# Staging the transposed router weights in a second arena slot, and loading the router biases later

A Trainium2 kernel in raw Bass, reviewed for correctness before it was run.

## The reference

~~~python
import math
import jax, jax.numpy as jnp
from jax import lax
import numpy as np
D_MODEL = 2048
BATCH = 1
SEQ = 256
DEPTH = 1
CHUNK = 64
MIX_WIDTH = D_MODEL
CONV_CH = MIX_WIDTH // 2
SSM_CH = MIX_WIDTH - CONV_CH
CONV_WIDTH = 31
SSM_GROUP_WIDTH = 16
SSM_GROUPS = SSM_CH // SSM_GROUP_WIDTH
SSM_STATE = 64
IN_COLS = 2 * CONV_CH + 2 * SSM_CH
N_GROUPS = 4
EXPERTS_PER_GROUP = 8
TOP_K = 2
D_EXPERT = 512
EPS = 1e-6
kernel_name = 'hymba_conformer_s5_hmoe_trunk'
def rms_norm(x, g):
    xf = x.astype(jnp.float32)
    y = xf * lax.rsqrt(jnp.mean(xf * xf, axis=-1, keepdims=True) + EPS)
    return (y * g.astype(jnp.float32)).astype(x.dtype)
def layer_norm(x, g, b):
    xf = x.astype(jnp.float32)
    mu = jnp.mean(xf, axis=-1, keepdims=True)
    var = jnp.mean(jnp.square(xf - mu), axis=-1, keepdims=True)
    y = (xf - mu) * lax.rsqrt(var + EPS)
    return (y * g.astype(jnp.float32) + b.astype(jnp.float32)).astype(x.dtype)
def modulate(h, shift, scale):
    return h * (1.0 + scale[:, None, :]) + shift[:, None, :]
def conformer_conv(val, gate, dw_w, dw_b, ln_g, ln_b):
    z = val * jax.nn.sigmoid(gate)
    z = lax.conv_general_dilated(
        z, dw_w[:, None, :].astype(z.dtype), window_strides=(1,),
        padding=[(CONV_WIDTH - 1, 0)],
        dimension_numbers=('NWC', 'WIO', 'NWC'),
        feature_group_count=CONV_CH) + dw_b
    z = layer_norm(z, ln_g, ln_b)
    return jax.nn.silu(z)
def s5_ssm(u, gate, a_re, a_im, b_re, b_im, c_re, c_im, d_skip, log_dt):
    dtype = u.dtype
    bsz, seq, _ = u.shape
    f32 = jnp.float32
    uf = u.astype(f32).reshape(bsz, seq, SSM_GROUPS, SSM_GROUP_WIDTH)
    dt = jnp.exp(log_dt.astype(f32))[:, None]
    lr, li = a_re.astype(f32), a_im.astype(f32)
    mag = jnp.exp(lr * dt)
    ang = li * dt
    abar_re, abar_im = mag * jnp.cos(ang), mag * jnp.sin(ang)
    den = lr * lr + li * li
    nr, ni = abar_re - 1.0, abar_im
    f_re = (nr * lr + ni * li) / den
    f_im = (ni * lr - nr * li) / den
    br, bi = b_re.astype(f32), b_im.astype(f32)
    bb_re = f_re[..., None] * br - f_im[..., None] * bi
    bb_im = f_re[..., None] * bi + f_im[..., None] * br
    bu_re = jnp.einsum('blgh,gph->blgp', uf, bb_re)
    bu_im = jnp.einsum('blgh,gph->blgp', uf, bb_im)
    a_seq_re = jnp.broadcast_to(abar_re, (1, seq, SSM_GROUPS, SSM_STATE))
    a_seq_im = jnp.broadcast_to(abar_im, (1, seq, SSM_GROUPS, SSM_STATE))
    def combine(e1, e2):
        a1r, a1i, b1r, b1i = e1
        a2r, a2i, b2r, b2i = e2
        ar = a1r * a2r - a1i * a2i
        ai = a1r * a2i + a1i * a2r
        brr = a2r * b1r - a2i * b1i + b2r
        bii = a2r * b1i + a2i * b1r + b2i
        return (ar, ai, brr, bii)
    _, _, s_re, s_im = lax.associative_scan(combine, (a_seq_re, a_seq_im, bu_re, bu_im), axis=1)
    y = (jnp.einsum('blgp,ghp->blgh', s_re, c_re.astype(f32))
         - jnp.einsum('blgp,ghp->blgh', s_im, c_im.astype(f32)))
    y = y + uf * d_skip.astype(f32).reshape(SSM_GROUPS, SSM_GROUP_WIDTH)
    y = y.reshape(bsz, seq, SSM_CH)
    return (jax.nn.gelu(y) * jax.nn.sigmoid(gate.astype(f32))).astype(dtype)
def hier_moe(h, rg_w, rg_b, re_w, re_b, w_gate, w_up, w_down):
    bsz, seq, d = h.shape
    f32 = jnp.float32
    t = h.reshape(bsz * seq, d)
    g_logits = (t @ rg_w + rg_b).astype(f32)
    g_prob = jax.nn.softmax(g_logits, axis=-1)
    g_idx = jnp.argmax(g_logits, axis=-1)
    g_w = jnp.take_along_axis(g_prob, g_idx[:, None], axis=-1)
    e_logits = (jnp.einsum('td,gde->tge', t, re_w) + re_b).astype(f32)
    e_sel = jnp.take_along_axis(e_logits, g_idx[:, None, None], axis=1)[:, 0]
    top_v, top_i = lax.top_k(e_sel, TOP_K)
    top_w = jax.nn.softmax(top_v, axis=-1) * g_w
    e_w = jnp.sum(jax.nn.one_hot(top_i, EXPERTS_PER_GROUP, dtype=f32) * top_w[..., None], axis=1)
    comb = (jax.nn.one_hot(g_idx, N_GROUPS, dtype=f32)[:, :, None] * e_w[:, None, :]).astype(t.dtype)
    y = jnp.zeros_like(t)
    for g in range(N_GROUPS):
        a = jnp.einsum('td,edf->tef', t, w_gate[g])
        u = jnp.einsum('td,edf->tef', t, w_up[g])
        hm = jax.nn.silu(a) * u * comb[:, g, :, None]
        y = y + jnp.einsum('tef,efd->td', hm, w_down[g])
    return y.reshape(bsz, seq, d)
def setup_inputs(seed: int = 0) -> dict:
    key = jax.random.key(seed)
    ks = jax.random.split(key, 32)
    f32 = jnp.float32
    L, D = DEPTH, D_MODEL
    nrm = lambda k, shape, s: jax.random.normal(k, shape, f32) * s
    gain = lambda k, shape: 1.0 + 0.02 * jax.random.normal(k, shape, f32)
    n_idx = jnp.arange(SSM_STATE, dtype=f32)
    a_re = -0.5 + 0.01 * jax.random.normal(ks[10], (L, SSM_GROUPS, SSM_STATE), f32)
    a_im = math.pi * n_idx + 0.01 * jax.random.normal(ks[11], (L, SSM_GROUPS, SSM_STATE), f32)
    log_dt = jax.random.uniform(ks[18], (L, SSM_GROUPS), f32, math.log(1e-3), math.log(1e-1))
    return {
        'x': jax.random.normal(ks[0], (BATCH, SEQ, D), f32),
        'c': jax.random.normal(ks[1], (BATCH, D), f32),
        'w_ada': nrm(ks[2], (L, D, 6 * D), 0.5 * D ** -0.5),
        'b_ada': nrm(ks[3], (L, 6 * D), 0.02),
        'norm1_g': gain(ks[4], (L, D)),
        'w_in': nrm(ks[5], (L, D, IN_COLS), D ** -0.5),
        'conv_w': nrm(ks[6], (L, CONV_WIDTH, CONV_CH), CONV_WIDTH ** -0.5),
        'conv_b': nrm(ks[7], (L, CONV_CH), 0.02),
        'conv_ln_g': gain(ks[8], (L, CONV_CH)),
        'conv_ln_b': nrm(ks[9], (L, CONV_CH), 0.02),
        'ssm_a_re': a_re,
        'ssm_a_im': a_im,
        'ssm_b_re': nrm(ks[12], (L, SSM_GROUPS, SSM_STATE, SSM_GROUP_WIDTH), (2 * SSM_GROUP_WIDTH) ** -0.5),
        'ssm_b_im': nrm(ks[13], (L, SSM_GROUPS, SSM_STATE, SSM_GROUP_WIDTH), (2 * SSM_GROUP_WIDTH) ** -0.5),
        'ssm_c_re': nrm(ks[14], (L, SSM_GROUPS, SSM_GROUP_WIDTH, SSM_STATE), (2 * SSM_STATE) ** -0.5),
        'ssm_c_im': nrm(ks[15], (L, SSM_GROUPS, SSM_GROUP_WIDTH, SSM_STATE), (2 * SSM_STATE) ** -0.5),
        'ssm_d': nrm(ks[16], (L, SSM_CH), 1.0),
        'ssm_log_dt': log_dt,
        'out_norm_conv_g': gain(ks[17], (L, CONV_CH)),
        'out_norm_ssm_g': gain(ks[19], (L, SSM_CH)),
        'w_out': nrm(ks[20], (L, MIX_WIDTH, D), MIX_WIDTH ** -0.5),
        'norm2_g': gain(ks[21], (L, D)),
        'router_group_w': nrm(ks[22], (L, D, N_GROUPS), D ** -0.5),
        'router_group_b': nrm(ks[23], (L, N_GROUPS), 0.01),
        'router_expert_w': nrm(ks[24], (L, N_GROUPS, D, EXPERTS_PER_GROUP), D ** -0.5),
        'router_expert_b': nrm(ks[25], (L, N_GROUPS, EXPERTS_PER_GROUP), 0.01),
        'exp_w_gate': nrm(ks[26], (L, N_GROUPS, EXPERTS_PER_GROUP, D, D_EXPERT), D ** -0.5),
        'exp_w_up': nrm(ks[27], (L, N_GROUPS, EXPERTS_PER_GROUP, D, D_EXPERT), D ** -0.5),
        'exp_w_down': nrm(ks[28], (L, N_GROUPS, EXPERTS_PER_GROUP, D_EXPERT, D), D_EXPERT ** -0.5),
        'final_norm_g': gain(ks[29], (D,)),
    }
def reference(x, c, w_ada, b_ada, norm1_g, w_in, conv_w, conv_b, conv_ln_g, conv_ln_b,
              ssm_a_re, ssm_a_im, ssm_b_re, ssm_b_im, ssm_c_re, ssm_c_im, ssm_d, ssm_log_dt,
              out_norm_conv_g, out_norm_ssm_g, w_out, norm2_g,
              router_group_w, router_group_b, router_expert_w, router_expert_b,
              exp_w_gate, exp_w_up, exp_w_down, final_norm_g):
    c_act = jax.nn.silu(c)
    for l in range(DEPTH):
        mod = c_act @ w_ada[l] + b_ada[l]
        shift1, scale1, gate1, shift2, scale2, gate2 = jnp.split(mod, 6, axis=-1)
        h = modulate(rms_norm(x, norm1_g[l]), shift1, scale1)
        p = h @ w_in[l]
        o = 0
        conv_val = p[..., o:o + CONV_CH]; o += CONV_CH
        conv_gate = p[..., o:o + CONV_CH]; o += CONV_CH
        ssm_in = p[..., o:o + SSM_CH]; o += SSM_CH
        ssm_gate = p[..., o:o + SSM_CH]
        y_conv = conformer_conv(conv_val, conv_gate, conv_w[l], conv_b[l], conv_ln_g[l], conv_ln_b[l])
        y_ssm = s5_ssm(ssm_in, ssm_gate, ssm_a_re[l], ssm_a_im[l], ssm_b_re[l], ssm_b_im[l],
                       ssm_c_re[l], ssm_c_im[l], ssm_d[l], ssm_log_dt[l])
        y = jnp.concatenate([rms_norm(y_conv, out_norm_conv_g[l]),
                             rms_norm(y_ssm, out_norm_ssm_g[l])], axis=-1) @ w_out[l]
        x = x + gate1[:, None, :] * y
        h = modulate(rms_norm(x, norm2_g[l]), shift2, scale2)
        y = hier_moe(h, router_group_w[l], router_group_b[l], router_expert_w[l], router_expert_b[l],
                     exp_w_gate[l], exp_w_up[l], exp_w_down[l])
        x = x + gate2[:, None, :] * y
    return rms_norm(x, final_norm_g)
_drawn_inputs = setup_inputs
def setup_inputs(seed=0):
    import zlib
    import numpy as np
    out = dict(_drawn_inputs(seed))
    spreads = {}
    factors = {'norm1_g': 4.998,
     'conv_b': 4.071,
     'conv_ln_g': 5.516,
     'conv_ln_b': 8.0,
     'ssm_a_re': 64.0,
     'ssm_a_im': 3.22,
     'ssm_b_re': 16.407,
     'ssm_b_im': 24.891,
     'ssm_c_re': 4.102,
     'ssm_c_im': 3.747,
     'ssm_log_dt': 3.367,
     'out_norm_conv_g': 6.849,
     'out_norm_ssm_g': 5.464,
     'norm2_g': 3.822,
     'router_group_b': 7.467,
     'router_expert_b': 6.633,
     'final_norm_g': 8.095}
    for name, (base, spread) in spreads.items():
        noise = np.random.default_rng([zlib.crc32(name.encode()), seed]).standard_normal(out[name].shape)
        drawn = base * np.exp(spread * noise) if base else spread * noise
        out[name] = __import__('jax').numpy.asarray(drawn.astype(out[name].dtype))
    for name, factor in factors.items():
        out[name] = (out[name] * factor).astype(out[name].dtype)
    return out
~~~

## The kernel before

This version failed with a data race:

~~~text
RaceCondition: Single-core race (core 0)
WRITE(arena) without proper synchronization with prior op WRITE(arena) which is Pool instruction #13, but this WRITE is only synchronized with Pool instructions through #4. The current op is SDMA packets on HWDGE queue of Activation (qActDynamicHW) engines 0,1,2,3,4,5,6,7,8,9,10,11,12,13,14,15 (#24 on engine 0).
Prior Instruction I-4454 :  PL Memset out=[dt.float32@arena_set+29184:[[31232, 128], [1, 2048]]] mode=Const constant=0  update:S[b_blocks_zeroed]++1
Current Instruction I-3929 : ACT DMACopy out=[dt.float32@arena_set+30848:[[31232, 128], [1, 4]]] in=[dt.float32@in_router_group_b_set:[[0, 128], [1, 4]]] queue=qActDynamicHW mode=Copy oob_is_err=True cce_op=AluOpType.bypass single_packet=False ant_dge_precooked=True  update:S[router_weights_landed]+=16
~~~

Parts that the change does not touch are left out, as marked.

~~~python
import math
from contextlib import ExitStack
import concourse.bass as bass
from concourse import mybir
ALU = mybir.AluOpType
ACT = mybir.ActivationFunctionType
AX = mybir.AxisListType
F32 = mybir.dt.float32
I32 = mybir.dt.int32
U32 = mybir.dt.uint32
P = 128
D = 2048
T = 256
TT = T // P
KD = D // P
CH = 1024
CT_ = CH // P
TAPS = 31
PAD = TAPS - 1
G, HG, S = 64, 16, 64
PAIRS = G // 2
QUADS = PAIRS // 4
HALF = T // 2
NG, NE, F = 4, 8, 512
EXP = NG * NE
SLOTS = 64
BE = 4
NB = EXP // BE
JOBS = (T // SLOTS) * NB
N = 512
EPS = 1e-6
MAGIC = 1.5 * 2.0 ** 23
TWO_PI_DOWN = 6.283185
PI_DOWN = 3.1415925
# ... lines 35 to 37 left out
RING = 12
UNIT = 2048
A_UNITS, B_UNITS, C_UNITS, D_UNITS = 36, 92, 16, 48
# ... lines 41 to 53 left out
D_BASE = A_UNITS + B_UNITS + C_UNITS
D_USES = [13 if s < 8 else 10 for s in range(RING)]
CHUNKS = [(2048, "u"), (1024, "gate"), (0, "value"), (1536, "gate"), (512, "value"), (2560, "u"),
          (3072, "out_gate"), (3584, "out_gate")]
FIRST_TILE = [0, 0, 0, 4, 4, 4, 0, 4]
U_CHUNKS, VALUE_CHUNKS = (0, 5), (2, 4)
ADA_PARTS = [2, 3, 4, 5]
DRIVE_AT = [4, 5, 7, 8, 24, 26, 28, 30]
READ_AT = [7, 8, 10, 11, 28, 30, 32, 34]
SUM_AT = [25, 27, 29]
SIDE_STEPS = 35
# ... lines 65 to 70 left out
def trunk(nc, a, out):
    ctx = ExitStack()
    with ctx:
        def sb(name, shape, dt=F32):
            return ctx.enter_context(nc.sbuf_tensor(name, shape, dt))
        def sem(name):
            return ctx.enter_context(nc.semaphore(name))
        ring = sb("ring", [P, RING, UNIT])
        KB = 256
# ... lines 80 to 155 left out
            words = math.prod(shape)
            v = arena[0:parts, place[0]:place[0] + words]
            place[0] += words
            if dt_ != F32:
                v = v.bitcast(dt_)
            if len(shape) == 2:
                v = v.rearrange("p (a b) -> p a b", a=shape[0])
            if len(shape) == 3:
                v = v.rearrange("p (a b c) -> p a b c", a=shape[0], b=shape[1])
            return v
        before = small([P])
        ones = small([P])
        lgT = small([T], parts=NG + EXP)
        sel = small([TT, 3, EXP])
        comb = small([TT, EXP])
        assert place[0] <= 98 * KB
        place = [int(92 * KB)]
        lg = small([TT, NG + EXP])
        gp = small([TT, 8])
        top = small([TT, 8])
        topi = small([TT, 8], U32)
        etop = small([TT, 8])
        etopi = small([TT, 8], U32)
        rt = small([TT, 16])
        rank = small([TT, EXP])
        rankc = small([TT, BE])
        counts = small([EXP])
        assert place[0] <= 94 * KB
        wst = at(16, P * (NG + EXP), KD)
        wr = at(118, KD * (NG + EXP)).rearrange("p (k e) -> p k e", k=KD)
        wrb = at(61, KD * (NG + EXP)).rearrange("p (k e) -> p k e", k=KD)
        rbias = at(120.5, NG + EXP)
        ab_rows = at(116.5, P, 2 * KD)
        ab = at(121.5, 2 * KD)
        lbias = at(121.75, NG + EXP)
        wrbs = at(120.75, NG + EXP)
        jm = at(118, JOBS * JOBS).rearrange("p (j x) -> p j x", j=JOBS)
        jb = at(114, 6 * JOBS).rearrange("p (j x) -> p j x", j=6)
        jobtab = at(116, 2 * JOBS).rearrange("p (j x) -> p j x", j=2)
        jobi = at(116.5, JOBS, 1).bitcast(I32)
        jobn = at(117, 1, 1).bitcast(I32)
        ps = ctx.enter_context(nc.psum_tensor("ps", [P, 8, N], F32))
        ab_dram = nc.dram_tensor("scale_shift_scratch", [2, D], F32, kind="Internal").ap()
        gate_dram = nc.dram_tensor("gate_scratch", [2, D], F32, kind="Internal").ap()
        landed = [sem(f"unit_landed_{s}") for s in range(RING)]
        consumed = sem("units_consumed")
        x_landed = sem("x_landed")
        c_landed = sem("c_landed")
        setup_landed = sem("setup_landed")
        wr_landed = sem("router_weights_landed")
        late_landed = sem("late_setup_landed")
        consts_ready = sem("constants_ready")
        blocks_zero = sem("b_blocks_zeroed")
        token_consts = sem("token_sum_constants_ready")
        sum_consts = sem("sum_constants_ready")
        pool_order = sem("pool_order")
        vec_order = sem("vector_order")
# ... lines 213 to 228 left out
        cw_turned = sem("conv_weights_turned")
        cw_stored = sem("conv_weights_stored")
        params_turned = sem("ssm_params_turned")
        params_stored = sem("ssm_params_stored")
        bdiag_ready = sem("b_blocks_ready")
        cexp_ready = sem("c_blocks_ready")
        bc_turned = sem("b_c_blocks_turned")
        bc_stored = sem("b_c_blocks_stored")
        phase_ready = sem("table_phase_ready")
        table_sin = sem("table_sin_done")
        table_abs = sem("table_abs_done")
        tables_ready = sem("tables_ready")
        ada_done = sem("ada_part_done")
        ada_copied = sem("ada_part_copied")
        own_ready = sem("own_mask_ready")
        columns_ready = sem("mod_columns_ready")
        parts_ready = sem("mod_parts_ready")
        scaled_x = sem("x_scaled")
        shift_ready = sem("shift1_ready")
        shift_rows = sem("shift_rows_done")
        shift_rows_kept = sem("shift_rows_kept")
        shift_columns = sem("shift_columns_done")
        shift_kept = sem("shift_columns_kept")
        h_ready = sem("h_ready")
        chunk_done = sem("chunk_done")
        chunk_stored = sem("chunk_bank_stored")
        z_ready = sem("z_tiles_ready")
        wr_turned = sem("router_weights_turned")
        side_done = sem("side_bank_done")
        side_stored = sem("side_bank_stored")
        pads_ready = sem("conv_pads_ready")
        drive_done = sem("drive_done")
        drive_read = sem("drive_read")
        states_ready = sem("states_ready")
        skip_ready = sem("skip_diagonal_ready")
        conv_step = sem("conv_step")
        gated = sem("ssm_gated")
        squares = sem("squares_ready")
        reduced = sem("tiles_added")
        sums = sem("sums_done")
        sum_kept = sem("sums_kept")
        centred = sem("conv_centred")
        scaled = sem("conv_scaled")
        swished = sem("conv_swished")
        ys_ready = sem("ssm_normed")
        yc_ready = sem("conv_normed")
        gate_stored = sem("gate_in_dram")
        gate_landed = sem("gate_landed")
        gate2_landed = sem("gate2_landed")
        gain_landed = sem("final_gain_landed")
        x_again = sem("x_landed_again")
        out_done = sem("out_chunk_done")
        x1_ready = sem("x1_chunk_ready")
        x1_squares = sem("x1_squares")
        n2_var = sem("norm2_variance")
        n2_root = sem("norm2_root")
        n2_rstd = sem("norm2_rstd")
# ... lines 286 to 294 left out
        lbias_done = sem("logit_bias_done")
        wr_ready = sem("router_weights_packed")
        logits_done = sem("logits_done")
        logits_biased = sem("logits_biased")
# ... lines 299 to 336 left out
        B_LIST, PART_END = [], []
# ... lines 338 to 349 left out
        C_ORDER = [(n, q) for n in range(3) for q in (0, 1)] + [(n, q) for n in range(3) for q in (2, 3)] \
            + [(3, q) for q in range(4)]
        OUT_BANKS = [(0, 1), (4, 5), (2, 3), (0, 1)]
        block = ctx.enter_context(nc.Block())
        @block.sync
        def _(sp):
# ... lines 356 to 358 left out
            last_user = {}
            def start(n, s, dst, src):
                if s in last_user:
                    sp.wait_ge(consumed, turn(last_user[s]) + 1)
                last_user[s] = n
                sp.dma_start(dst, src).then_inc(landed[s], 16)
            def w_in_unit(n, chunk, k):
                s, _u = ring_use(n)
# ... lines 367 to 395 left out
            def job_units(j, e0):
                m = 0
                for pr in range(2):
                    for stage in range(3):
                        for u in range(4):
                            for x in range(2):
# ... lines 402 to 404 left out
                                if stage < 2:
                                    w = (w_gate, w_up)[stage]
                                    src = w[bass.ds(e, 1), :, u * UNIT:(u + 1) * UNIT].rearrange("e p n -> (e p) n")
                                    dst = ring[:, s, :]
                                else:
                                    src = w_down[bass.ds(e, 1), :, :, u * N:(u + 1) * N].rearrange("e p j n -> (e p) j n")
                                    dst = ring[:, s, :].rearrange("p (j n) -> p j n", j=4)
                                sp.dma_start(dst, src).then_inc(landed[s], 16)
                                m += 1
            with sp.Fori(0, NB) as j:
# ... lines 415 to 428 left out
        def _(pe):
            mm = nc.tensor.matmul
            def tr(dst, src, k):
                return nc.tensor.transpose(dst, src, ident[0:k, 0:k])
            def ada_unit(n, bank, k):
                s, u = ring_use(n)
# ... lines 435 to 457 left out
                    for j in range(4):
                        if k == 0 and it > 0 and j % 2 == 0:
                            pe.wait_ge(chunk_stored, 2 * it - 1 + j // 2)
                        last = mm(ps[:, j // 2, (j % 2) * T:(j % 2 + 1) * T],
                                  ring[:, s, kk * N + j * P:kk * N + (j + 1) * P], hT[:, k, :],
                                  start=(k == 0 and j % 2 == 0), stop=(k == KD - 1), skip_group_check=True)
                return last
            pe.wait_ge(c_silu, 1)
            for k in range(KD):
                ada_unit(k, 0, k).then_inc(consumed, 1)
                if k == 0:
                    pe.wait_ge(consts_ready, 1)
                if 4 <= k < 8:
                    turn_x(2 * (k - 4))
                    turn_x(2 * (k - 4) + 1)
                if k == 9:
                    pe.wait_ge(setup_landed, 16 * 15)
                    for c in range(CT_):
                        tr(ps[:, 2, c * 32:(c + 1) * 32], cwst[:, c * P:(c + 1) * P], 32)
                    tr(ps[:, 2, 256:296], vst, 40).then_inc(cw_turned, 1)
                if k == 11:
                    pe.wait_ge(x_stored, 8)
                    for c in range(2):
                        for h in range(HG):
                            last = tr(ps[:, 4 + c, h * 32:(h + 1) * 32],
                                      bst[:, c, :].rearrange("p (s h) -> p h s", h=HG)[:, h, :], 32)
                    last.then_inc(b_turned, 1)
                if k == 13:
                    pe.wait_ge(wr_landed, 16 * 7)
                    for e in range(NG + EXP):
                        g, width = (0, NG) if e < NG else (NG + (e - NG) // NE * NE, NE)
                        o = P * g + e - g
                        dst = ps[:, 2, 296 + e * KD:296 + (e + 1) * KD] if e < NG else ps[:, 1, (e - NG) * KD:(e - NG + 1) * KD]
                        last = tr(dst, wst[:, o:o + (P - 1) * width + 1:width], KD)
                    last.then_inc(wr_turned, 1)
                if k == 14:
                    pe.wait_ge(params_ready, 1)
                    for i, slot in enumerate((6, 10, 15, 16)):
                        last = tr(ps[:, 3, i * 32:(i + 1) * 32], prm[:, slot, :], 32)
                    last.then_inc(params_turned, 1)
            pe.drain().then_inc(ada_done, 1)
            for u in range(2):
                chunk_unit(CHUNK_0 + u, 0, u)
            pe.wait_ge(cw_stored, 1)
            for k in range(KD):
                ada_unit(SHIFT + k, 2, k).then_inc(consumed, 1)
                if k in (3, 6):
                    chunk_unit(CHUNK_0 + 1 + k // 3, 0, 1 + k // 3)
                if k == 6:
                    pe.drain().then_inc(chunk_done, 1)
                if k >= 8:
                    pe.wait_ge(bdiag_ready, 1)
                    pe.wait_ge(cexp_ready, 1)
                    b = k - 8
                    for q in range(4):
                        c, qq = (b % 4) // 2, (b % 2) * 4 + q
                        if b < 4:
                            src = bdiag[:, c, :, :, :].rearrange("p r g h -> p (r g h)")[:, qq * P:(qq + 1) * P]
                        else:
                            src = cexp[:, c, qq, :, :].rearrange("p g s -> p (g s)")
                        if b >= 4:
                            pe.wait_ge(bc_stored, b - 3)
                        last = tr(ps[:, 4 + b % 4, q * P:(q + 1) * P], src, P)
                    last.then_inc(bc_turned, 1)
            pe.drain().then_inc(ada_done, 1)
# ... lines 523 to 595 left out
            def out_units(ms):
                for m in ms:
                    c, q = C_ORDER[m]
                    s, use = ring_use(A_UNITS + B_UNITS + m)
                    pe.wait_ge(landed[s], 16 * (use + 1))
                    src, k0 = (uT, 4 * q - 8) if q >= 2 else (conv, 4 * q)
                    if m == 0:
                        pe.wait_ge(chunk_stored, 16)
# ... lines 604 to 610 left out
                    for kk in range(4):
                        for t in range(TT):
# ... lines 613 to 615 left out
                            end = q == 3 and kk == 3
                            last = mm(ps[:, OUT_BANKS[c][t], :], src[:, k0 + kk, t * P:(t + 1) * P],
                                      ring[:, s, kk * N:(kk + 1) * N], start=first, stop=end, skip_group_check=True)
                    last.then_inc(consumed, 1)
# ... lines 620 to 634 left out
            def logits(n):
                for k in range(4 * n, 4 * n + 4):
                    if k < 14:
                        pe.wait_ge(x1_kept, k // 2 + 1)
                    else:
                        pe.wait_ge(x1_last_kept, 1)
                    last = mm(ps[0:NG + EXP, 4, 0:T], wr[:, k, :], x1T[:, k, :], start=(k == 0), stop=(k == KD - 1),
                              skip_group_check=True)
                return last
# ... lines 644 to 754 left out
        def _(act):
            A = nc.scalar.activation
            for dst, src in (
                (ldt[:, :], a["ssm_log_dt"][0].rearrange("(r g) -> r g", g=2)),
                (prm[:, 0, :], a["ssm_a_re"][0].rearrange("(r g) s -> r (g s)", g=2)),
                (prm[:, 1, :], a["ssm_a_im"][0].rearrange("(r g) s -> r (g s)", g=2)),
            ):
                act.dma_start(dst, src).then_inc(setup_landed, 16)
            act.wait_ge(c_landed, 16)
            A(ccol[:, :], ccol[:, :], ACT.Silu).then_inc(c_silu, 1)
            for dst, src in (
                (bst[:, 0, :], a["ssm_b_re"][0].rearrange("(r g) s h -> r (g s h)", g=2)),
                (bst[:, 1, :], a["ssm_b_im"][0].rearrange("(r g) s h -> r (g s h)", g=2)),
# ... lines 768 to 770 left out
                (vst[0:8, :], a["conv_ln_g"][0].rearrange("(c p) -> c p", p=P)),
                (vst[8:16, :], a["conv_ln_b"][0].rearrange("(c p) -> c p", p=P)),
                (vst[16:24, :], a["out_norm_conv_g"][0].rearrange("(c p) -> c p", p=P)),
                (vst[24:32, :], a["out_norm_ssm_g"][0].rearrange("(c p) -> c p", p=P)),
                (vst[32:40, :], a["ssm_d"][0].rearrange("(c p) -> c p", p=P)),
            ):
                act.dma_start(dst, src).then_inc(setup_landed, 16)
            for dst, src in (
                (g1[:, :], col(a["norm1_g"][0])),
                (g2[:, :], col(a["norm2_g"][0])),
                (bada1, a["b_ada"][0, 0:2 * D].rearrange("(m p k) -> p m k", m=2, k=KD)),
                (bada[:, :, :], a["b_ada"][0, 2 * D:].rearrange("(m p k) -> p m k", m=4, k=KD)),
            ):
                act.dma_start(dst, src).then_inc(late_landed, 16)
            for t in range(TT):
                act.wait_ge(x_landed, 16 * TT)
                A(ring[:, 8 + t, :], xr[:, t, :], ACT.Square, accum_out=ss[:, t:t + 1]).then_inc(x_squares, 1)
            for dst, src in (
                (cst[:, 0, :, :], a["ssm_c_re"][0].rearrange("(q g) h s -> (g h) q s", q=QUADS)),
                (cst[:, 1, :, :], a["ssm_c_im"][0].rearrange("(q g) h s -> (g h) q s", q=QUADS)),
            ):
                act.dma_start(dst, src).then_inc(setup_landed, 16)
            for dst, src in (
                (wst[:, 0:P * NG], a["router_group_w"][0].rearrange("(k p) g -> k (p g)", k=KD)),
                (wst[:, P * NG:P * (NG + NE)], a["router_expert_w"][0, 0].rearrange("(k p) e -> k (p e)", k=KD)),
                (wst[:, P * (NG + NE):P * (NG + 2 * NE)], a["router_expert_w"][0, 1].rearrange("(k p) e -> k (p e)", k=KD)),
                (wst[:, P * (NG + 2 * NE):P * (NG + 3 * NE)], a["router_expert_w"][0, 2].rearrange("(k p) e -> k (p e)", k=KD)),
                (wst[:, P * (NG + 3 * NE):P * (NG + 4 * NE)], a["router_expert_w"][0, 3].rearrange("(k p) e -> k (p e)", k=KD)),
                (rbias[:, 0:NG], a["router_group_b"].to_broadcast([P, NG])),
                (rbias[:, NG:], a["router_expert_b"].rearrange("o g e -> o (g e)").to_broadcast([P, EXP])),
            ):
                act.dma_start(dst, src).then_inc(wr_landed, 16)
            act.wait_ge(x_var, 1)
            A(rstd[:, 2:4], rstd[:, 0:2], ACT.Sqrt).then_inc(x_root, 1)
            for b in range(8):
                act.wait_ge(x_turned, b + 1)
                nc.scalar.copy(hT[:, 2 * b:2 * b + 2, :].rearrange("p k t -> p (k t)"),
                               ps[:, 4 + b % 4, :]).then_inc(x_stored, 1)
            act.wait_ge(setup_landed, 16 * 15)
            A(dt[:, :], ldt[:, :], ACT.Exp).then_inc(dt_ready, 1)
            act.wait_ge(decay_in, 1)
            A(prm[:, 6, :], prm[:, 2, :], ACT.Exp).then_inc(decay_ready, 1)
            act.wait_ge(angle_in, 1)
            A(prm[:, 7, :], prm[:, 5, :], ACT.Sin).then_inc(angle_ready, 1)
            A(prm[:, 9, :], prm[:, 5, :], ACT.Abs).then_inc(angle_ready, 1)
            act.wait_ge(angle_ready, 2)
            A(prm[:, 8, :], prm[:, 9, :], ACT.Sin, scale=-1.0, bias=halfpi[0:32, :]).then_inc(angle_ready, 1)
            def ada_copy(n):
                act.wait_ge(ada_done, n + 3)
                if n:
                    act.wait_ge(columns_ready, n)
                nc.scalar.copy(modrow[:, :], ps[:, 2, :]).then_inc(ada_copied, 1)
            act.wait_ge(phase_ready, 1)
            for b in range(8):
                c, q = (b % 4) // 2, (b % 2) * 4
                act.wait_ge(bc_turned, b + 1)
                dst = (driveT if b < 4 else readT)[:, c, q:q + 4, :].rearrange("p q s -> p (q s)")
                nc.scalar.copy(dst, ps[:, 4 + b % 4, :]).then_inc(bc_stored, 1)
            A(sinT, cosT, ACT.Sin, scale=TWO_PI_DOWN).then_inc(table_sin, 1)
            A(rot128[:, 1, :], rot128[:, 0, :], ACT.Sin, scale=TWO_PI_DOWN).then_inc(table_sin, 1)
            act.wait_ge(table_sin, 2)
            A(cosT, cosT, ACT.Abs).then_inc(table_abs, 1)
            A(rot128[:, 0, :], rot128[:, 0, :], ACT.Abs).then_inc(table_abs, 1)
            act.wait_ge(table_abs, 2)
            A(cosT, cosT, ACT.Sin, scale=-TWO_PI_DOWN, bias=halfpi[:, :]).then_inc(tables_ready, 1)
            A(rot128[:, 0, :], rot128[:, 0, :], ACT.Sin, scale=-TWO_PI_DOWN, bias=halfpi[:, :]).then_inc(tables_ready, 1)
            act.wait_ge(pads_ready, 1)
            KIND = {"u": (ACT.Copy, uT), "gate": (ACT.Sigmoid, zT[:, :, PAD:]), "value": (ACT.Copy, vals),
                    "out_gate": (ACT.Sigmoid, sgT)}
            for g in range(SIDE_STEPS):
                it, u = divmod(g, 4)
                if u == 3 and it < 8:
                    act.wait_ge(chunk_done, it + 1)
                    func, dst = KIND[CHUNKS[it][1]]
                    if it == VALUE_CHUNKS[1]:
                        act.wait_ge(z_ready, 1)
                    if it == 6:
                        act.wait_ge(conv_step, CT_ * TAPS)
                    if it == 0:
                        act.wait_ge(shift_kept, 1)
                        for c in range(4):
                            ins = A(uT[:, c, :], ps[:, c // 2, (c % 2) * T:(c % 2 + 1) * T], ACT.Identity,
                                    bias=chunk_shift[:, c:c + 1])
                            if c % 2:
                                ins.then_inc(chunk_stored, 1)
                    for b in range(2 if it else 0):
                        c = (0 if CHUNKS[it][1] == "value" else FIRST_TILE[it]) + 2 * b
                        A(dst[:, c:c + 2, :], ps[:, b, :].rearrange("p (c t) -> p c t", c=2), func).then_inc(chunk_stored, 1)
                if g in PART_END:
                    ada_copy(PART_END.index(g))
                for job, q in side_jobs(g):
                    if job == "read":
                        act.wait_ge(side_done, q + 1)
                        A(uT[:, q, :], ps[:, 3, 0:T], ACT.Gelu_apprx_tanh).then_inc(side_stored, 1)
                    if job == "sum":
                        act.wait_ge(sums, q + 1)
                        if q == 0:
                            nc.scalar.copy(stat[:, 0, :], ps[:, 3, 0:T]).then_inc(sum_kept, 1)
                        else:
                            if q == 2:
# ... lines 871 to 902 left out
            def turned(n, h):
                act.wait_ge(x1_turned, 2 * n + h + 1)
                nc.scalar.copy(x1T[:, 4 * n + 2 * h:4 * n + 2 * h + 2, :].rearrange("p k t -> p (k t)"),
                               ps[:, 6 + h, :]).then_inc(x1_kept, 1)
            def square_x1(c):
# ... lines 908 to 925 left out
            act.wait_ge(logits_done, 1)
            nc.scalar.copy(lgT[:, :], ps[0:NG + EXP, 4, 0:T]).then_inc(logits_biased, 1)
            act.wait_ge(exp_in, 1)
            A(rt[:, :, 0:4], rt[:, :, 0:4], ACT.Exp).then_inc(exp_done, 1)
            act.wait_ge(exp_in, 2)
            A(rt[:, :, 6:7], rt[:, :, 5:6], ACT.Exp).then_inc(exp_done, 1)
            for t in range(TT):
                nc.scalar.copy(acc[:, t, :], x1[:, t, :]).then_inc(acc_ready, 1)
            act.wait_ge(gate_stored, 32)
            act.dma_start(gate2, gate_dram[1:2, :].to_broadcast([P, D])).then_inc(gate2_landed, 16)
            act.dma_start(fgain, a["final_norm_g"].rearrange("(o d) -> o d", o=1).to_broadcast([P, D])).then_inc(gain_landed, 16)
            def job(j):
                for pr in range(2):
# ... lines 939 to 944 left out
                    act.wait_ge(hidden_turned, j * 2 + pr + 1)
                    nc.scalar.copy(hidT.rearrange("p j s -> p (j s)"), ps[:, 4 + pr, :]).then_inc(hidden_stored, 1)
                for m in range(8):
                    n, t = divmod(m, 2)
# ... lines 949 to 963 left out
        def _(pool):
# ... lines 965 to 1041 left out
            link(gp_.tensor_tensor(jm, jm, flag.unsqueeze(1).to_broadcast([P, JOBS, JOBS]), ALU.mult))
            def row_sums(dst):
                w = JOBS // 2
                while w:
                    link(gp_.tensor_tensor(jm[:, :, 0:w], jm[:, :, 0:w], jm[:, :, w:2 * w], ALU.add))
                    w //= 2
                link(gp_.tensor_copy(dst, jm[:, :, 0]))
            row_sums(pos)
            link(gp_.tensor_tensor(most, pos, flag, ALU.add))
# ... lines 1051 to 1061 left out
        def _(dve):
            V = nc.vector
# ... lines 1064 to 1091 left out
            link(V.tensor_scalar(k_, ang, 1.0 / (2 * math.pi), MAGIC, ALU.mult, ALU.add))
            link(V.tensor_scalar(k_, k_, MAGIC, None, ALU.subtract))
            link(V.scalar_tensor_tensor(r_, k_, -C1, ang, ALU.mult, ALU.add))
            link(V.scalar_tensor_tensor(r_, k_, -C2, r_, ALU.mult, ALU.add))
            link(V.scalar_tensor_tensor(r_, k_, -C3, r_, ALU.mult, ALU.add))
            link(V.tensor_scalar(r_, r_, PI_DOWN, -PI_DOWN, ALU.min, ALU.max))
            V.tensor_scalar(turns, r_, 1.0 / (2 * math.pi), None, ALU.mult).then_inc(angle_in, 1)
            dve.wait_ge(decay_ready, 1)
            dve.wait_ge(angle_ready, 3)
            link(V.tensor_tensor(nr, mag, cos_, ALU.mult))
            link(V.tensor_tensor(ni, mag, sin_, ALU.mult))
            link(V.tensor_scalar(nr, nr, 1.0, None, ALU.subtract))
            link(V.tensor_tensor(t1, re, re, ALU.mult))
            link(V.tensor_tensor(t2, im, im, ALU.mult))
            link(V.tensor_tensor(t1, t1, t2, ALU.add))
            link(V.reciprocal(rden, t1))
            link(V.tensor_tensor(t1, nr, re, ALU.mult))
            link(V.tensor_tensor(t2, ni, im, ALU.mult))
            link(V.tensor_tensor(t1, t1, t2, ALU.add))
            link(V.tensor_tensor(f_re, t1, rden, ALU.mult))
            link(V.tensor_tensor(t1, ni, re, ALU.mult))
            link(V.tensor_tensor(t2, nr, im, ALU.mult))
            link(V.tensor_tensor(t1, t1, t2, ALU.subtract))
            V.tensor_tensor(f_im, t1, rden, ALU.mult).then_inc(params_ready, 1)
            dve.wait_ge(cw_turned, 1)
            link(V.tensor_copy(cwT[:, :, :].rearrange("p c t -> p (c t)"), ps[:, 2, 0:256]))
            V.tensor_copy(vT[:, :, :].rearrange("p n c -> p (n c)"), ps[:, 2, 256:296]).then_inc(cw_stored, 1)
            dve.wait_ge(wr_turned, 1)
            link(V.tensor_copy(wr[:, :, 0:NG], ps[:, 2, 296:296 + NG * KD].rearrange("p (e k) -> p k e", e=NG)))
            V.tensor_copy(wr[:, :, NG:], ps[:, 1, :].rearrange("p (e k) -> p k e", e=EXP)).then_inc(wr_ready, 1)
            def columns(bank, part):
                dve.wait_ge(ada_done, 1 + bank // 2)
                link(V.tensor_tensor(modrow[:, :].rearrange("p (i k) -> p i k", k=KD),
                                     ps[:, bank, :].rearrange("p (i k) -> p i k", k=KD),
                                     own[:, :].unsqueeze(2).to_broadcast([P, 32, KD]), ALU.mult))
                link(V.tensor_reduce(mod[:, part, :], modrow[:, :].rearrange("p (i k) -> p k i", k=KD), AX.X, ALU.add))
            dve.wait_ge(late_landed, 16 * 4)
            columns(0, 1)
            link(V.tensor_tensor(mod[:, 1, :], mod[:, 1, :], bada1[:, 1, :], ALU.add))
            link(V.scalar_tensor_tensor(mod[:, 1, :], mod[:, 1, :], 1.0, g1[:, :], ALU.add, ALU.mult))
            dve.wait_ge(x_stored, 8)
            for k in range(KD):
                V.tensor_scalar(hT[:, k, :], hT[:, k, :], mod[:, 1, k:k + 1], None, ALU.mult).then_inc(scaled_x, 1)
            dve.wait_ge(scaled_x, KD)
            dve.wait_ge(setup_landed, 16 * 15)
            for c in range(2):
                for g in range(2):
                    ins = V.tensor_scalar(cexp[:, c, :, g, :], cst[:, c, :, :], odd[:, g:g + 1], None, ALU.mult)
                    if c == 0 or g == 0:
                        link(ins)
                    else:
                        ins.then_inc(cexp_ready, 1)
            dve.wait_ge(params_turned, 1)
            V.tensor_copy(par[:, :, :].rearrange("p n q -> p (n q)"), ps[:, 3, 0:128]).then_inc(params_stored, 1)
            dve.wait_ge(params_stored, 1)
            link(V.tensor_copy(decay[:, :], par[:, 0, :]))
            dve.wait_ge(b_turned, 1)
            dve.wait_ge(blocks_zero, 1)
# ... lines 1150 to 1285 left out
            dve.wait_ge(ab_turned, 1)
            V.tensor_copy(ab, ps[:, 6, 0:2 * KD]).then_inc(ab_kept, 1)
            dve.wait_ge(ab_kept, 1)
            dve.wait_ge(parts_ready, 3)
            dve.wait_ge(gate_landed, 16)
            dve.wait_ge(x_again, 16)
            for m in range(8):
                c, t = divmod(m, 2)
                if m == 4:
                    dve.wait_ge(wr_ready, 1)
                    scale, shift = (ab[:, i * KD:(i + 1) * KD].unsqueeze(2).to_broadcast([P, KD, NG + EXP]) for i in range(2))
                    link(V.tensor_tensor(wrb, wr, shift, ALU.mult))
                    link(V.tensor_reduce(wrbs, wrb.rearrange("p k e -> p e k"), AX.X, ALU.add))
                    V.tensor_tensor(wr, wr, scale, ALU.mult).then_inc(weights_ready, 1)
                dve.wait_ge(out_done, c + 1)
                link(V.tensor_tensor(gtmp[:, t, :], ps[:, OUT_BANKS[c][t], :], gate1[:, c * N:(c + 1) * N], ALU.mult))
                cc = slice(c * N, (c + 1) * N)
                V.tensor_tensor(x1[:, t, cc], x1[:, t, cc], gtmp[:, t, :], ALU.add).then_inc(x1_ready, 1)
                dve.wait_ge(x1_ready, m + 1)
            dve.wait_ge(x1_turned, 8)
            V.tensor_copy(x1T[:, 14:16, :].rearrange("p k t -> p (k t)"), ps[:, 7, :]).then_inc(x1_last_kept, 1)
            dve.wait_ge(x1_squares, 8)
            link(V.tensor_reduce(rstd[:, 0:2], ss[:, :].rearrange("p (t c) -> p t c", t=TT), AX.X, ALU.add))
            V.tensor_scalar(rstd[:, 0:2], rstd[:, 0:2], 1.0 / D, EPS, ALU.mult, ALU.add).then_inc(n2_var, 1)
            dve.wait_ge(n2_root, 1)
            V.reciprocal(rstd[:, 0:2], rstd[:, 2:4]).then_inc(n2_rstd, 1)
            dve.wait_ge(n2_rstd, 1)
            dve.wait_ge(lbias_done, 1)
            link(V.tensor_tensor(lbias, ps[:, 5, 0:NG + EXP], rbias, ALU.add))
            link(V.memset(gp[:, :, :], -3.0e38))
            dve.wait_ge(logits_turned, 1)
            for t in range(TT):
                link(V.scalar_tensor_tensor(lg[:, t, :], ps[:, 1, t * 64:t * 64 + NG + EXP], rstd[:, t:t + 1], lbias,
                                            ALU.mult, ALU.add))
            link(V.tensor_copy(gp[:, :, 0:NG], lg[:, :, 0:NG]))
            for t in range(TT):
                link(V.max(top[:, t, :], gp[:, t, :]))
                link(V.max_index(topi[:, t, :], top[:, t, :], gp[:, t, :]))
            V.tensor_tensor(rt[:, :, 0:4], lg[:, :, 0:NG], top[:, :, 0:1].to_broadcast([P, TT, NG]),
                            ALU.subtract).then_inc(exp_in, 1)
            gi = rt[:, :, 4:5]
            link(V.tensor_copy(gi, topi[:, :, 0:1]))
            group_hot = comb[:, :, 0:NG]
            link(V.tensor_tensor(group_hot, iota[:, 0:NG].unsqueeze(1).to_broadcast([P, TT, NG]),
                                 gi.to_broadcast([P, TT, NG]), ALU.is_equal))
            masked = sel[:, :, 0, :].rearrange("p t (e g) -> p t e g", g=NG)
            link(V.tensor_tensor(masked, lg[:, :, NG:].rearrange("p t (g e) -> p t e g", g=NG),
                                 group_hot.unsqueeze(2).to_broadcast([P, TT, NE, NG]), ALU.mult))
            esel = rank[:, :, 0:NE]
            link(V.tensor_reduce(esel, masked, AX.X, ALU.add))
            for t in range(TT):
                link(V.max(etop[:, t, :], esel[:, t, :]))
                link(V.max_index(etopi[:, t, :], etop[:, t, :], esel[:, t, :]))
            V.tensor_tensor(rt[:, :, 5:6], etop[:, :, 1:2], etop[:, :, 0:1], ALU.subtract).then_inc(exp_in, 1)
            link(V.tensor_copy(rt[:, :, 8:10], etopi[:, :, 0:2]))
            link(V.scalar_tensor_tensor(rt[:, :, 8:10], gi.to_broadcast([P, TT, 2]), float(NE), rt[:, :, 8:10],
                                        ALU.mult, ALU.add))
# ... lines 1343 to 1363 left out
            JOB_STEPS = 4
# ... lines 1365 to 1430 left out
NAMES = ["x", "c", "w_ada", "b_ada", "norm1_g", "w_in", "conv_w", "conv_b", "conv_ln_g", "conv_ln_b", "ssm_a_re",
         "ssm_a_im", "ssm_b_re", "ssm_b_im", "ssm_c_re", "ssm_c_im", "ssm_d", "ssm_log_dt", "out_norm_conv_g",
         "out_norm_ssm_g", "w_out", "norm2_g", "router_group_w", "router_group_b", "router_expert_w",
         "router_expert_b", "exp_w_gate", "exp_w_up", "exp_w_down", "final_norm_g"]
def kernel(**inputs):
    import numpy as np
# ... lines 1437 to 1440 left out
    for name in NAMES:
        arr = np.ascontiguousarray(inputs[name])
        arrays[f"in_{name}"] = arr
        aps[name] = nc.dram_tensor(f"in_{name}", arr.shape, mybir.dt.from_np(arr.dtype), kind="ExternalInput").ap()
    out = nc.dram_tensor("out_x", [1, T, D], F32, kind="ExternalOutput").ap()
# ... lines 1446 to 1449 left out
~~~

## The change

The router weights are loaded in contiguous rows, transposed on the tensor engine during the first modulation part, and kept for the logits much later. Their final home at 118 KB of the arena, with the bias row at 120.5 KB, lies inside the block-diagonal B buffer, which is still in use that early. The change evacuates the transposes to a staging view `wr_early` at 90 KB and has the scalar engine copy them to `wr` after the B and C blocks have been transposed and the tables built. The two bias loads move to that same later point and get their own semaphore, which the vector engine awaits before adding the biases.

~~~diff
--- before.py
+++ after.py
@@ -180,8 +180,9 @@
         rank = small([TT, EXP])
         rankc = small([TT, BE])
         counts = small([EXP])
         assert place[0] <= 94 * KB
+        wr_early = at(90, KD * (NG + EXP)).rearrange("p (k e) -> p k e", k=KD)
         wst = at(16, P * (NG + EXP), KD)
         wr = at(118, KD * (NG + EXP)).rearrange("p (k e) -> p k e", k=KD)
         wrb = at(61, KD * (NG + EXP)).rearrange("p (k e) -> p k e", k=KD)
         rbias = at(120.5, NG + EXP)
@@ -253,8 +254,10 @@
         chunk_done = sem("chunk_done")
         chunk_stored = sem("chunk_bank_stored")
         z_ready = sem("z_tiles_ready")
         wr_turned = sem("router_weights_turned")
+        wr_staged = sem("router_weights_staged")
+        rbias_landed = sem("router_bias_landed")
         side_done = sem("side_bank_done")
         side_stored = sem("side_bank_stored")
         pads_ready = sem("conv_pads_ready")
         drive_done = sem("drive_done")
@@ -482,9 +485,9 @@
                             last = tr(ps[:, 4 + c, h * 32:(h + 1) * 32],
                                       bst[:, c, :].rearrange("p (s h) -> p h s", h=HG)[:, h, :], 32)
                     last.then_inc(b_turned, 1)
                 if k == 13:
-                    pe.wait_ge(wr_landed, 16 * 7)
+                    pe.wait_ge(wr_landed, 16 * 5)
                     for e in range(NG + EXP):
                         g, width = (0, NG) if e < NG else (NG + (e - NG) // NE * NE, NE)
                         o = P * g + e - g
                         dst = ps[:, 2, 296 + e * KD:296 + (e + 1) * KD] if e < NG else ps[:, 1, (e - NG) * KD:(e - NG + 1) * KD]
@@ -795,10 +798,8 @@
                 (wst[:, P * NG:P * (NG + NE)], a["router_expert_w"][0, 0].rearrange("(k p) e -> k (p e)", k=KD)),
                 (wst[:, P * (NG + NE):P * (NG + 2 * NE)], a["router_expert_w"][0, 1].rearrange("(k p) e -> k (p e)", k=KD)),
                 (wst[:, P * (NG + 2 * NE):P * (NG + 3 * NE)], a["router_expert_w"][0, 2].rearrange("(k p) e -> k (p e)", k=KD)),
                 (wst[:, P * (NG + 3 * NE):P * (NG + 4 * NE)], a["router_expert_w"][0, 3].rearrange("(k p) e -> k (p e)", k=KD)),
-                (rbias[:, 0:NG], a["router_group_b"].to_broadcast([P, NG])),
-                (rbias[:, NG:], a["router_expert_b"].rearrange("o g e -> o (g e)").to_broadcast([P, EXP])),
             ):
                 act.dma_start(dst, src).then_inc(wr_landed, 16)
             act.wait_ge(x_var, 1)
             A(rstd[:, 2:4], rstd[:, 0:2], ACT.Sqrt).then_inc(x_root, 1)
@@ -833,8 +834,15 @@
             A(rot128[:, 0, :], rot128[:, 0, :], ACT.Abs).then_inc(table_abs, 1)
             act.wait_ge(table_abs, 2)
             A(cosT, cosT, ACT.Sin, scale=-TWO_PI_DOWN, bias=halfpi[:, :]).then_inc(tables_ready, 1)
             A(rot128[:, 0, :], rot128[:, 0, :], ACT.Sin, scale=-TWO_PI_DOWN, bias=halfpi[:, :]).then_inc(tables_ready, 1)
+            act.wait_ge(wr_staged, 1)
+            nc.scalar.copy(wr, wr_early).then_inc(wr_ready, 1)
+            for dst, src in (
+                (rbias[:, 0:NG], a["router_group_b"].to_broadcast([P, NG])),
+                (rbias[:, NG:], a["router_expert_b"].rearrange("o g e -> o (g e)").to_broadcast([P, EXP])),
+            ):
+                act.dma_start(dst, src).then_inc(rbias_landed, 16)
             act.wait_ge(pads_ready, 1)
             KIND = {"u": (ACT.Copy, uT), "gate": (ACT.Sigmoid, zT[:, :, PAD:]), "value": (ACT.Copy, vals),
                     "out_gate": (ACT.Sigmoid, sgT)}
             for g in range(SIDE_STEPS):
@@ -1116,10 +1124,10 @@
             dve.wait_ge(cw_turned, 1)
             link(V.tensor_copy(cwT[:, :, :].rearrange("p c t -> p (c t)"), ps[:, 2, 0:256]))
             V.tensor_copy(vT[:, :, :].rearrange("p n c -> p (n c)"), ps[:, 2, 256:296]).then_inc(cw_stored, 1)
             dve.wait_ge(wr_turned, 1)
-            link(V.tensor_copy(wr[:, :, 0:NG], ps[:, 2, 296:296 + NG * KD].rearrange("p (e k) -> p k e", e=NG)))
-            V.tensor_copy(wr[:, :, NG:], ps[:, 1, :].rearrange("p (e k) -> p k e", e=EXP)).then_inc(wr_ready, 1)
+            link(V.tensor_copy(wr_early[:, :, 0:NG], ps[:, 2, 296:296 + NG * KD].rearrange("p (e k) -> p k e", e=NG)))
+            V.tensor_copy(wr_early[:, :, NG:], ps[:, 1, :].rearrange("p (e k) -> p k e", e=EXP)).then_inc(wr_staged, 1)
             def columns(bank, part):
                 dve.wait_ge(ada_done, 1 + bank // 2)
                 link(V.tensor_tensor(modrow[:, :].rearrange("p (i k) -> p i k", k=KD),
                                      ps[:, bank, :].rearrange("p (i k) -> p i k", k=KD),
@@ -1310,8 +1318,9 @@
             dve.wait_ge(n2_root, 1)
             V.reciprocal(rstd[:, 0:2], rstd[:, 2:4]).then_inc(n2_rstd, 1)
             dve.wait_ge(n2_rstd, 1)
             dve.wait_ge(lbias_done, 1)
+            dve.wait_ge(rbias_landed, 32)
             link(V.tensor_tensor(lbias, ps[:, 5, 0:NG + EXP], rbias, ALU.add))
             link(V.memset(gp[:, :, :], -3.0e38))
             dve.wait_ge(logits_turned, 1)
             for t in range(TT):
~~~

## The check

The check is the build for the chip, then a run in the instruction-level simulator with its race detector on. The run must end, and the outputs must be finite and agree with the reference within bounds. The ways it can end:

A. it passes
B. a data race: two accesses to the same memory (SBUF, PSUM or DRAM) that nothing orders, a PSUM bank conflict among them
C. a semaphore race: a wait that different increments can meet, or an increment or clear that is not ordered with a wait and can change what the wait sees
D. deadlock or hang: instructions wait on each other for ever, whether the build finds the cycle, the simulator stops, or the run times out
E. NaN or inf turns up in an output or on the way
F. wrong values: finite, but they differ from the reference by more than the check allows
G. a read of memory that was never written or still holds another tile's data, or an access out of bounds
H. the build refuses the kernel: no space, an operand or instruction that the hardware rules do not allow, or a check of the builder such as low-precision accumulation
I. the chip stops the program with an error

## The review, before the run

**The reported race.** The Pool memset covers words 29184 to 31232, which is 114 to 122 KB. `rbias` starts at word 30848, and `wr` covers 118 to 120.25 KB, so both were inside it. Both writers are now ACT, after `act.wait_ge(bc_turned, b + 1)` for all eight `b`. The chain is Pool memset, `blocks_zero`, DVE build, `bdiag_ready`, PE transposes, `bc_turned`, ACT. The rbias DMAs inherit it. Closed.

**Counts.**
- `wr_landed` now gets five DMAs, and PE waits for `16 * 5`. Safe, provided no unseen line still waits for 112.
- `rbias_landed` gets two DMAs, and DVE waits for 32 before reading `rbias`. Safe.
- `wr_staged` comes from the second DVE copy, and the first is linked ahead of it. ACT waits for 1. Safe.
- `wr_ready` has one increment, now from ACT. DVE waits for it at `m == 4`, long afterwards. No cycle is visible.

**Transpose indices.** Group column `e` reads `p*4 + e`. Expert columns read `P*g + p*8 + (e-g)`. Both match the `(p g)` and `(p e)` rows of `wst`. Outputs take bank 2 columns 296 to 360 and all 512 columns of bank 1. The copies rearrange `(e k)` to `k e`. Correct.

**Staging slot.** `wr_early` covers words 23040 to 23616. Its last 64 words overlap `lg`, which starts at 23552, but `lg` is written only after the logits. Other tenants of 90 to 92.25 KB between the DVE copies and the ACT copy are in lines not shown. The next writer there must also follow ACT's read. Mid-phase use of 118 to 121 KB is equally unseen. This is a real residual risk of a race or of overwritten weights.

**PSUM bank 2, the place of least trust.** At `k == 9` PE puts the conv weights and vectors in columns 0 to 296 and raises `cw_turned`. DVE reads them with `link(V.tensor_copy(cwT..., ps[:, 2, 0:256]))` and the `vT` copy, then raises `cw_stored`. At `k == 13` PE writes the group router columns into the same bank, `ps[:, 2, 296 + e * KD:...]`, after waiting only for `wr_landed`. `pe.wait_ge(cw_stored, 1)` comes only after the first chunk units.

Other paths that might order the two:
- The `x_stored` wait at `k == 11` is met by ACT copies that precede the `dt`, decay and angle work.
- DVE reaches the conv-weight copy only after `angle_ready` reaches 3 and the whole parameter chain.
- `params_ready` is awaited at `k == 14`, after the write, and precedes the conv-weight copy on DVE anyway.
- In the visible code the ring waits depend on DMA and PE consumption.

So the DVE reads and the PE write, in the same bank and the same partitions, are unordered. The columns are disjoint, but the Trainium skill's PSUM page says accesses by two engines to one bank and quadrant collide even at different addresses, and that the guard must be per bank. The rest of the kernel guards whole banks, as `chunk_stored` does. The old version stopped at the bias DMA, apparently before PE reached this code, so its failure clears nothing here.

In time the two are close. PE needs four more 1 MiB units after `k == 9`, roughly 12 µs, while the DVE and ACT chain of small operations and table loads is of similar length.

**Bank 1 and later bank 2.** The chunk units need `hT` after DVE's scaling, which follows the router copies in DVE order. `scaled_x` should therefore order the reuse of both banks, if the unseen chunk wait uses it.

**Numerics.** Only an fp32 copy is added. No new NaN source is visible.

Whether the detector judges PSUM by bank or by byte decides most of this. If by byte, the version has a fair chance.

A 0.33, B 0.48, C 0.02, D 0.03, E 0.02, F 0.07, G 0.03, H 0.01, I 0.01

Forecast: B

## The result

The version failed with a data race.

~~~text
PsumBankConflict: PSUM bank conflict (core 0): PE WRITE(ps) and the earlier DVE READ(ps) both use PSUM bank 2, partitions 0-31, and nothing orders them: the earlier instruction is DVE instruction #36 and engine PE is only synchronized with DVE instructions through #10. Two engines may not access one 2048-byte PSUM bank within the same 32-partition quadrant at the same time, reads included and whether or not their bytes overlap (here partitions 0-127 on DVE and 0-127 on PE): the bank is one single-ported RAM per partition and the hardware does not arbitrate. On trn2 the NEFF runs to completion and NRT reports TRAINIUM_NC_ERROR_TYPE_PSUM_COLLISION (NRT_EXEC_COMPLETED_WITH_ERR, code 1004), a colliding read can return corrupted data and a colliding Activation or DVE write is mostly dropped; measured for every pairing of a PE write, an Activation read or write and a DVE read or write in one block, clean across quadrants and across banks. Order the two with a semaphore wait, or put them on different banks. (neuron-cc's scheduler fences such pairs, in a pass concourse does not run; Tile serializes the accesses to each PSUM bank.)
Prior Instruction I-4726 : DVE TensorCopy wait:S[vector_order]>=27 out=[dt.float32@vT_set:[[40, 128], [1, 40]]] in=[dt.float32@ps_set+1280:[[4096, 128], [1, 40]]]  update:S[conv_weights_stored]++1
Current Instruction I-1210 :  PE Matmult wait:S[router_weights_landed]>=80 out=[dt.float32@ps_set+1320:[[4096, 128], [1, 16]]] in=[dt.float32@ident_set:[[128, 16], [1, 16]], dt.float32@arena_set+4096:[[31232, 16], [4, 128]]] start_tensor_calc=True stop_tensor_calc=True is_transpose=True tile_size=(32, 128) tile_position=(0, 0) 
~~~

## The repair

A later version passed the same check. Against the failing version:

~~~diff
--- before.py
+++ after.py
@@ -484,19 +484,19 @@
                         for h in range(HG):
                             last = tr(ps[:, 4 + c, h * 32:(h + 1) * 32],
                                       bst[:, c, :].rearrange("p (s h) -> p h s", h=HG)[:, h, :], 32)
                     last.then_inc(b_turned, 1)
                 if k == 13:
                     pe.wait_ge(wr_landed, 16 * 5)
                     for e in range(NG + EXP):
                         g, width = (0, NG) if e < NG else (NG + (e - NG) // NE * NE, NE)
                         o = P * g + e - g
-                        dst = ps[:, 2, 296 + e * KD:296 + (e + 1) * KD] if e < NG else ps[:, 1, (e - NG) * KD:(e - NG + 1) * KD]
+                        dst = ps[:, 7, e * KD:(e + 1) * KD] if e < NG else ps[:, 6, (e - NG) * KD:(e - NG + 1) * KD]
                         last = tr(dst, wst[:, o:o + (P - 1) * width + 1:width], KD)
                     last.then_inc(wr_turned, 1)
                 if k == 14:
                     pe.wait_ge(params_ready, 1)
                     for i, slot in enumerate((6, 10, 15, 16)):
                         last = tr(ps[:, 3, i * 32:(i + 1) * 32], prm[:, slot, :], 32)
                     last.then_inc(params_turned, 1)
             pe.drain().then_inc(ada_done, 1)
             for u in range(2):
@@ -505,18 +505,19 @@
             for k in range(KD):
                 ada_unit(SHIFT + k, 2, k).then_inc(consumed, 1)
                 if k in (3, 6):
                     chunk_unit(CHUNK_0 + 1 + k // 3, 0, 1 + k // 3)
                 if k == 6:
                     pe.drain().then_inc(chunk_done, 1)
                 if k >= 8:
                     pe.wait_ge(bdiag_ready, 1)
                     pe.wait_ge(cexp_ready, 1)
+                    pe.wait_ge(wr_staged, 1)
                     b = k - 8
                     for q in range(4):
                         c, qq = (b % 4) // 2, (b % 2) * 4 + q
                         if b < 4:
                             src = bdiag[:, c, :, :, :].rearrange("p r g h -> p (r g h)")[:, qq * P:(qq + 1) * P]
                         else:
                             src = cexp[:, c, qq, :, :].rearrange("p g s -> p (g s)")
                         if b >= 4:
                             pe.wait_ge(bc_stored, b - 3)
@@ -1119,20 +1120,20 @@
             link(V.tensor_tensor(f_re, t1, rden, ALU.mult))
             link(V.tensor_tensor(t1, ni, re, ALU.mult))
             link(V.tensor_tensor(t2, nr, im, ALU.mult))
             link(V.tensor_tensor(t1, t1, t2, ALU.subtract))
             V.tensor_tensor(f_im, t1, rden, ALU.mult).then_inc(params_ready, 1)
             dve.wait_ge(cw_turned, 1)
             link(V.tensor_copy(cwT[:, :, :].rearrange("p c t -> p (c t)"), ps[:, 2, 0:256]))
             V.tensor_copy(vT[:, :, :].rearrange("p n c -> p (n c)"), ps[:, 2, 256:296]).then_inc(cw_stored, 1)
             dve.wait_ge(wr_turned, 1)
-            link(V.tensor_copy(wr_early[:, :, 0:NG], ps[:, 2, 296:296 + NG * KD].rearrange("p (e k) -> p k e", e=NG)))
-            V.tensor_copy(wr_early[:, :, NG:], ps[:, 1, :].rearrange("p (e k) -> p k e", e=EXP)).then_inc(wr_staged, 1)
+            link(V.tensor_copy(wr_early[:, :, 0:NG], ps[:, 7, 0:NG * KD].rearrange("p (e k) -> p k e", e=NG)))
+            V.tensor_copy(wr_early[:, :, NG:], ps[:, 6, :].rearrange("p (e k) -> p k e", e=EXP)).then_inc(wr_staged, 1)
             def columns(bank, part):
                 dve.wait_ge(ada_done, 1 + bank // 2)
                 link(V.tensor_tensor(modrow[:, :].rearrange("p (i k) -> p i k", k=KD),
                                      ps[:, bank, :].rearrange("p (i k) -> p i k", k=KD),
                                      own[:, :].unsqueeze(2).to_broadcast([P, 32, KD]), ALU.mult))
                 link(V.tensor_reduce(mod[:, part, :], modrow[:, :].rearrange("p (i k) -> p k i", k=KD), AX.X, ALU.add))
             dve.wait_ge(late_landed, 16 * 4)
             columns(0, 1)
             link(V.tensor_tensor(mod[:, 1, :], mod[:, 1, :], bada1[:, 1, :], ALU.add))
~~~

## Which parts matter

Each of these was run through the same check:

- only the part of the repair at lines 493 to 493 (from `dst = ps[:, 2, 296 + e * KD:296 + (e + 1) * KD] if e < NG else ps[:, 1`) of the failing version: read memory that it had not written, or went out of bounds ("RuntimeError: Attempt to read data for psum tensor ps (id: 1) accessed memory that's uninitialized")
- only the part of the repair at lines 514 to 514 (from `b = k - 8`) of the failing version: failed with a data race, as before
- only the part of the repair at lines 1128 to 1129 (from `link(V.tensor_copy(wr_early[:, :, 0:NG], ps[:, 2, 296:296 + NG * KD].r`) of the failing version: failed with a data race, as before
- the repair without its part at lines 493 to 493 (from `dst = ps[:, 2, 296 + e * KD:296 + (e + 1) * KD] if e < NG else ps[:, 1`) of the failing version: failed with a data race, as before
- the repair without its part at lines 514 to 514 (from `b = k - 8`) of the failing version: passed the check
- the repair without its part at lines 1128 to 1129 (from `link(V.tensor_copy(wr_early[:, :, 0:NG], ps[:, 2, 296:296 + NG * KD].r`) of the failing version: read memory that it had not written, or went out of bounds ("RuntimeError: Attempt to read data for psum tensor ps (id: 1) accessed memory that's uninitialized")

## Why

**The fault.** PE writes PSUM bank 2 while nothing orders it after a DVE read of the same bank.

At `k == 9` PE transposes the conv weights into columns 0 to 256 of bank 2, then `tr(ps[:, 2, 256:296], vst, 40).then_inc(cw_turned, 1)`. DVE copies these out and signals on the second copy: `V.tensor_copy(vT..., ps[:, 2, 256:296]).then_inc(cw_stored, 1)`. At `k == 13` PE waits only for `pe.wait_ge(wr_landed, 16 * 5)`, then writes the group router columns to `ps[:, 2, 296 + e * KD:296 + (e + 1) * KD]`. The wait that would order the pair, `pe.wait_ge(cw_stored, 1)`, stands after the whole loop.

**The message.** The DVE operand `ps_set+1280` is 2 · 512 + 256, the `vT` copy. The PE output `ps_set+1320` is 2 · 512 + 296, with source `arena_set+4096`, which is the start of `wst` at 16 KB. So the write is trip `e = 0` of the router loop. The wait `>=80` is `16 * 5`. The columns are disjoint, but the bank and partitions are the same.

PE was synchronised with DVE only through instruction #10, and the copy is #36. DVE reaches that copy only after its parameter chain; `params_ready` precedes the copy on DVE and PE awaits it only at `k == 14`, so it could not help.

**Origin.** The destination line is not in the change. The version before had the same bank-2 write and the same DVE reads of the conv columns. Its run reported the arena race instead, and the change removed that report.

**The repair.**
- Line 493 sends the router transposes to banks 7 and 6.
- Lines 1128 to 1129 make DVE read them there.

PE then writes no router data into bank 2. The visible next use of bank 2 by PE, the `SHIFT` units, follows `cw_stored`. Banks 6 and 7 are free at `k == 13`: they held the x transposes, and PE waited for `x_stored` to reach 8 at `k == 11`. The B transposes at `k == 11` use banks 4 and 5. This is a cure, because the two accesses no longer share a bank.

The runs agree.
- Line 493 alone, or the repair without 1128 to 1129, leaves DVE reading PSUM that was never written.
- Lines 1128 to 1129 alone, or the repair without 493, still race.

The two must go together.

`pe.wait_ge(wr_staged, 1)` at line 514 is not needed for this check: the repair passed without it, and alone it left the race. It would order the reuse of banks 6 and 7 by the block transposes. PE already waits there for `cexp_ready`, which DVE raises after the router copies in its own order.

**Not settled.** Line 493 moves both banks at once, so no run shows whether bank 1 had to move. It is also unknown whether the old layout would have raced again when PE next wrote banks 1 and 2. A wait for `cw_stored` before the router transposes would order the reported pair; no cycle is visible in the printed lines, but this is not run.

## On a chip

Yes, if the two accesses overlap in time: the Trainium skill's page "PSUM — Partial Sum Buffer" says the hardware does not arbitrate such a pair even at disjoint columns, raises `PSUM_COLLISION` with status 1004, and can return wrong data to the reader, here the values copied into `vT`. The tool message says the same. Whether the timing makes them overlap is not shown.

## The review in hindsight

The review named the cause and the letter. The deciding step was to list every visible wait on PE between the `k == 9` and `k == 13` writes, and to see that `pe.wait_ge(cw_stored, 1)` "comes only after the first chunk units". It then ruled out `x_stored` and `params_ready` as substitutes by their place in ACT and DVE order, and applied the rule per bank, not per column.

It also saw that the earlier failure cleared nothing at this place. That matches the result, since the conflicting lines were already there.

One weak spot is the closing line, "If by byte, the version has a fair chance", which left 0.33 on passing. The tool judged by bank and quadrant. The timing estimate of about 12 µs decided nothing, because the detector asks for ordering.

Its doubt about unseen tenants of the 90 KB staging slot was fair. The later version kept `wr_early` at 90 KB and passed.

## What to carry to other kernels

When an engine starts writing another column range of a PSUM bank, find the wait that orders it after every other engine's access to that bank, reads included; disjoint columns do not help within a 32-partition quadrant. A wait for the input data, such as a DMA semaphore, does not by itself show that the bank is free. When moving data to another bank, move the writer and the reader together, and check who last used the new bank and who uses it next. A race reported first can hide an older one in lines that the fix never touches.
